# Weight splitting moved to ScalarE and an accumulating DMA, and the decode-token depthwise convolution rewritten as windowed products with reductions

A Trainium2 kernel in Tile, reviewed for correctness before it was run.

## The reference

~~~python
import jax, jax.numpy as jnp
from jax import lax
import numpy as np
D_MODEL = 1024
BATCH = 1
SEQ = 1024
DEPTH = 1
DEC_BATCH = 8
DEC_SEQ = 8
PAST_LEN = 8192
PAGE_SIZE = 128
N_META = 16
D_CONV = D_MODEL
D_POOL = D_MODEL
CONV_WIDTH = 31
POOL_WINDOWS = (2, 4, 8, 16)
N_POOL_GROUPS = len(POOL_WINDOWS)
POOL_GROUP = D_POOL // N_POOL_GROUPS
POOL_MAX = max(POOL_WINDOWS)
CONV_BUF = CONV_WIDTH - 1
POOL_BUF = POOL_MAX - 1
RMS_EPS = 1e-6
LN_EPS = 1e-5
SPLITS = (D_CONV, D_CONV, D_CONV, D_POOL, D_POOL, D_MODEL, D_MODEL)
D_IN = sum(SPLITS)
kernel_name = "gated_conformer_conv_multiscale_pool_decoder_step"
def rmsnorm(x, g):
    xf = x.astype(jnp.float32)
    y = xf * lax.rsqrt(jnp.mean(xf * xf, axis=-1, keepdims=True) + RMS_EPS)
    return (y * g.astype(jnp.float32)).astype(x.dtype)
def layernorm(x, g, b):
    xf = x.astype(jnp.float32)
    mu = jnp.mean(xf, axis=-1, keepdims=True)
    var = jnp.mean(jnp.square(xf - mu), axis=-1, keepdims=True)
    y = (xf - mu) * lax.rsqrt(var + LN_EPS)
    return (y * g.astype(jnp.float32) + b.astype(jnp.float32)).astype(x.dtype)
def causal_depthwise_conv(u, buf, w, b):
    ext = jnp.concatenate([buf.astype(u.dtype), u], axis=1)
    y = lax.conv_general_dilated(ext, w[:, None, :].astype(u.dtype), window_strides=(1,), padding='VALID',
                                 dimension_numbers=('NWC', 'WIO', 'NWC'), feature_group_count=u.shape[-1])
    return y + b.astype(u.dtype), ext[:, -CONV_BUF:]
def multiscale_pool(u, buf, start_pos):
    T = u.shape[1]
    ext = jnp.concatenate([buf.astype(u.dtype), u], axis=1)
    cs = jnp.cumsum(ext.astype(jnp.float32), axis=1)
    cs = jnp.pad(cs, ((0, 0), (1, 0), (0, 0)))
    hi = cs[:, POOL_BUF + 1:POOL_BUF + 1 + T]
    pos = start_pos + jnp.arange(T)
    outs = []
    for g, w in enumerate(POOL_WINDOWS):
        sl = slice(g * POOL_GROUP, (g + 1) * POOL_GROUP)
        lo = cs[:, POOL_BUF + 1 - w:POOL_BUF + 1 - w + T, sl]
        cnt = jnp.minimum(w, pos + 1).astype(jnp.float32)[None, :, None]
        outs.append((hi[..., sl] - lo) / cnt)
    mean = jnp.concatenate(outs, axis=-1)
    return (mean - u.astype(jnp.float32)).astype(u.dtype), ext[:, -POOL_BUF:]
def mixer_layer(x, buf_conv, buf_pool, start_pos, norm_g, w_in, conv_w, conv_b, ln_g, ln_b,
                w_conv_out, w_pool_mix, pool_scale, w_pool_out, w_out):
    h = rmsnorm(x, norm_g)
    z = jnp.einsum('btd,de->bte', h, w_in)
    idx = np.cumsum(SPLITS)[:-1].tolist()
    a_val, a_gate, a_silu, p_in, p_silu, g_a, g_b = jnp.split(z, idx, axis=-1)
    u = a_val * jax.nn.sigmoid(a_gate)
    c, new_conv = causal_depthwise_conv(u, buf_conv, conv_w, conv_b)
    c = jax.nn.silu(layernorm(c, ln_g, ln_b)) * jax.nn.silu(a_silu)
    br_a = jnp.einsum('btc,cd->btd', c, w_conv_out)
    pooled, new_pool = multiscale_pool(p_in, buf_pool, start_pos)
    B_, T_ = pooled.shape[:2]
    pg = pooled.reshape(B_, T_, N_POOL_GROUPS, POOL_GROUP)
    q = jnp.einsum('btgc,gce->btge', pg, w_pool_mix).reshape(B_, T_, D_POOL)
    q = q * pool_scale * jax.nn.silu(p_silu)
    br_b = jnp.einsum('btc,cd->btd', q, w_pool_out)
    merged = jax.nn.sigmoid(g_a) * br_a + jax.nn.sigmoid(g_b) * br_b
    return x + jnp.einsum('btd,de->bte', merged, w_out), new_conv, new_pool
def run_trunk(x, bufs_conv, bufs_pool, start_pos, norm_g, w_in, conv_w, conv_b, ln_g, ln_b,
              w_conv_out, w_pool_mix, pool_scale, w_pool_out, w_out, final_g):
    new_c, new_p = [], []
    for l in range(DEPTH):
        x, nc, npool = mixer_layer(x, bufs_conv[l], bufs_pool[l], start_pos, norm_g[l], w_in[l], conv_w[l],
                                   conv_b[l], ln_g[l], ln_b[l], w_conv_out[l], w_pool_mix[l], pool_scale[l],
                                   w_pool_out[l], w_out[l])
        new_c.append(nc)
        new_p.append(npool)
    return rmsnorm(x, final_g), jnp.stack(new_c), jnp.stack(new_p)
def setup_inputs(seed: int = 0) -> dict:
    key = jax.random.key(seed)
    ks = jax.random.split(key, 20)
    f32 = jnp.float32
    nrm = lambda k, s, sc: jax.random.normal(k, s, f32) * sc
    return {
        'x_prompt': nrm(ks[0], (BATCH, SEQ, D_MODEL), 1.0),
        'x_sample': nrm(ks[1], (DEC_BATCH, DEC_SEQ, D_MODEL), 1.0),
        'state_conv': nrm(ks[2], (DEPTH, DEC_BATCH, CONV_BUF, D_CONV), 0.5),
        'state_pool': nrm(ks[3], (DEPTH, DEC_BATCH, POOL_BUF, D_POOL), 1.0),
        'meta_tokens': nrm(ks[4], (N_META, D_MODEL), 1.0),
        'norm_g': 1.0 + nrm(ks[5], (DEPTH, D_MODEL), 0.1),
        'w_in': nrm(ks[6], (DEPTH, D_MODEL, D_IN), D_MODEL ** -0.5),
        'conv_w': nrm(ks[7], (DEPTH, CONV_WIDTH, D_CONV), CONV_WIDTH ** -0.5),
        'conv_b': nrm(ks[8], (DEPTH, D_CONV), 0.01),
        'ln_g': 1.0 + nrm(ks[9], (DEPTH, D_CONV), 0.1),
        'ln_b': nrm(ks[10], (DEPTH, D_CONV), 0.01),
        'w_conv_out': nrm(ks[11], (DEPTH, D_CONV, D_MODEL), D_CONV ** -0.5),
        'w_pool_mix': nrm(ks[12], (DEPTH, N_POOL_GROUPS, POOL_GROUP, POOL_GROUP), POOL_GROUP ** -0.5),
        'pool_scale': 1.0 + nrm(ks[13], (DEPTH, D_POOL), 0.1),
        'w_pool_out': nrm(ks[14], (DEPTH, D_POOL, D_MODEL), D_POOL ** -0.5),
        'w_out': nrm(ks[15], (DEPTH, D_MODEL, D_MODEL), D_MODEL ** -0.5),
        'final_g': 1.0 + nrm(ks[16], (D_MODEL,), 0.1),
    }
def reference(x_prompt, x_sample, state_conv, state_pool, meta_tokens, norm_g, w_in, conv_w, conv_b,
              ln_g, ln_b, w_conv_out, w_pool_mix, pool_scale, w_pool_out, w_out, final_g):
    B = x_prompt.shape[0]
    meta = jnp.broadcast_to(meta_tokens.astype(x_prompt.dtype)[None], (B, N_META, D_MODEL))
    xp = jnp.concatenate([meta, x_prompt], axis=1)
    zc = jnp.zeros((DEPTH, B, CONV_BUF, D_CONV), x_prompt.dtype)
    zp = jnp.zeros((DEPTH, B, POOL_BUF, D_POOL), x_prompt.dtype)
    yp, new_state_conv_prompt, new_state_pool_prompt = run_trunk(
        xp, zc, zp, 0, norm_g, w_in, conv_w, conv_b, ln_g, ln_b, w_conv_out, w_pool_mix,
        pool_scale, w_pool_out, w_out, final_g)
    y_prompt = yp[:, N_META:]
    y_sample, new_state_conv_sample, new_state_pool_sample = run_trunk(
        x_sample, state_conv, state_pool, PAST_LEN, norm_g, w_in, conv_w, conv_b, ln_g, ln_b,
        w_conv_out, w_pool_mix, pool_scale, w_pool_out, w_out, final_g)
    return (y_prompt, y_sample, new_state_conv_prompt, new_state_pool_prompt,
            new_state_conv_sample, new_state_pool_sample)
_drawn_inputs = setup_inputs
def setup_inputs(seed=0):
    import zlib
    import numpy as np
    out = dict(_drawn_inputs(seed))
    spreads = {}
    factors = {'conv_b': 8.0, 'ln_b': 30.904}
    for name, (base, spread) in spreads.items():
        noise = np.random.default_rng([zlib.crc32(name.encode()), seed]).standard_normal(out[name].shape)
        drawn = base * np.exp(spread * noise) if base else spread * noise
        out[name] = __import__('jax').numpy.asarray(drawn.astype(out[name].dtype))
    for name, factor in factors.items():
        out[name] = (out[name] * factor).astype(out[name].dtype)
    return out
~~~

## The kernel before

This version passed the check below.

~~~python
from contextlib import ExitStack, contextmanager
import concourse.bass as bass
import concourse.tile as tile
from concourse import mybir
from concourse._compat import with_exitstack
F32 = mybir.dt.float32
F32R = mybir.dt.float32r
AF = mybir.ActivationFunctionType
ALU = mybir.AluOpType
P = 128
D = 1024
NK = D // P
META = 16
SEQ = 1024
TP = META + SEQ
DB, DS = 8, 8
TS = DB * DS
TALL = TP + TS
N1 = TALL // 3
T2 = TALL - META
TP2 = SEQ
CW = 31
CB = CW - 1
PB = 15
CUT1 = (0, N1, 2 * N1, TALL)
CUT2 = (0, 364, 726, T2)
EW = CB + TP + DB * (CB + DS)
PW = TP + DB * (PB + DS)
WINDOWS = (2, 4, 8, 16)
RMS_EPS = 1e-6
LN_EPS = 1e-5
NSLOT = 38
CONV_LATER = 4000
WARM = 8
NX = 5
STATS_AT, SPREAD_AT = (2, 5), (2, 7)
ORDER = "c0 b0 c1 b1 b2 c2 b3 b4 c3 b5 b6 c4 b7 a0 c5 a1 a2 c6 a3 a4 c7 a5 a6 a7 s0 s1 s2"
VG, GG, SG, PG, PSG, GAG, GBG = (8 * i for i in range(7))
OFF_NG, OFF_CB, OFF_LG, OFF_LB, OFF_PS, OFF_CW = 0, 8, 16, 24, 32, 40
NPAR = 40 + NK * CW
@with_exitstack
def hybrid_trunk_kernel(
    ctx: ExitStack,
    tc: tile.TileContext,
    xT: bass.AP,
    xres: bass.AP,
    sconv: bass.AP,
    spool: bass.AP,
    par: bass.AP,
    fg: bass.AP,
    idn: bass.AP,
    w_in: bass.AP,
    w_co: bass.AP,
    w_mix: bass.AP,
    w_po: bass.AP,
    w_out: bass.AP,
    y_prompt: bass.AP,
    y_sample: bass.AP,
    o_cp: bass.AP,
    o_pp: bass.AP,
    o_cs: bass.AP,
    o_ps: bass.AP,
):
    nc = tc.nc
    act, dve, pe, pool, sp = nc.scalar, nc.vector, nc.tensor, nc.gpsimd, nc.sync
    const = ctx.enter_context(tc.tile_pool(name="const", bufs=1))
    wp = ctx.enter_context(tc.tile_pool(name="wp", bufs=3))
    sl = ctx.enter_context(tc.tile_pool(name="sl", bufs=NSLOT))
    sm = ctx.enter_context(tc.tile_pool(name="sm", bufs=2))
    dram = ctx.enter_context(tc.tile_pool(name="dram", bufs=1, space=bass.MemoryType.DRAM))
    ps3 = ctx.enter_context(tc.tile_pool(name="ps3", bufs=2, space=bass.MemoryType.PSUM))
    ps1 = ctx.enter_context(tc.tile_pool(name="ps1", bufs=2, space=bass.MemoryType.PSUM))
    def slot(name, n=T2, dt=F32):
        return sl.tile([P, n], dt, tag="slot", name=name, bufs=NSLOT, padded_shape=[P, TALL])
    def bank3(name):
        return ps3.tile([P, 3, 512], F32, tag="bank3", name=name)
    pv = const.tile([P, NPAR], F32, name="pv")
    ident = const.tile([P, P], F32, name="ident")
    ones = const.tile([P, P], F32, name="ones")
    pool.memset(ones, 1.0 / D)
    def col(off, i):
        return pv[:, off + i : off + i + 1]
    def split(dst_h, dst_l, src):
        act.copy(dst_h, src)
        dve.tensor_tensor(dst_l, src, dst_h.bitcast(F32), ALU.subtract)
    def load_w(src, name):
        raw = wp.tile([P, NK, P], F32, tag="raw", name=f"raw_{name}", bufs=2)
        h = wp.tile([P, NK, P], F32R, tag="wh", name=f"wh_{name}")
        l = wp.tile([P, NK, P], F32R, tag="wl", name=f"wl_{name}")
        sp.dma_start(out=raw, in_=src)
        def ready():
            split(h, l, raw)
            return h, l
        return ready
    def load_w_now(src, name):
        return load_w(src, name)()
    @contextmanager
    def later():
        keep = tc.cur_priority
        tc.cur_priority = keep + CONV_LATER
        yield
        tc.cur_priority = keep
    def gemm(out, w, xs, c0, cut, ns=range(3), nk=NK, m0=0, ks=None):
        wh, wl = w
        xh, xl = xs
        for k in ks or range(nk):
            for i, (a, b) in enumerate(((wh, xh), (wh, xl), (wl, xh))):
                for j in ns:
                    pe.matmul(
                        out[:, j, : cut[j + 1] - cut[j]],
                        a[:, k, m0 : m0 + P],
                        b[k][:, c0 + cut[j] : c0 + cut[j + 1]],
                        start=(k == 0 and i == 0),
                        stop=(k == nk - 1 and i == 2),
                    )
    def v3(ap, n):
        return ap.rearrange("p (a b) -> p a b", b=n)
    def pieces(ps, t):
        n, m = CUT2[1], CUT2[2] - CUT2[1]
        return (ps[:, 0, :n], t[:, :n]), (ps[:, 1:, :m], v3(t[:, n:], m))
    def refine(r, a, t):
        dve.tensor_tensor(t, r, r, ALU.mult)
        dve.scalar_tensor_tensor(t, t, -0.5, a, ALU.mult, ALU.mult)
        dve.scalar_tensor_tensor(r, t, 1.5, r, ALU.add, ALU.mult)
    def token_tiles(n):
        return [min(i * P, n - P) for i in range((n + P - 1) // P)]
    def root_stats(ssum, n, eps, name):
        tiles = token_tiles(n)
        nt = len(tiles)
        ps = ps1.tile([P, 512], F32, tag="ps1", name=f"pst_{name}")
        for i, lo in enumerate(tiles):
            pe.matmul(ps[:, 2 * i : 2 * i + 2], ssum[:, lo : lo + P], ones[:, :2], start=True, stop=True)
        a, r, t = (sm.tile([P, 2 * nt], F32, tag=f"ir{x}", name=f"ir{x}_{name}", bufs=1) for x in "art")
        dve.tensor_scalar(a, ps[:, : 2 * nt], eps, None, ALU.add)
        act.activation(r, a, AF.Sqrt)
        dve.reciprocal(r, r)
        refine(r, a, t)
        return r
    def spread(r, n, name):
        tiles = token_tiles(n)
        nt = len(tiles)
        out = slot(f"ir_{name}", n)
        for g in range(0, nt, 4):
            ps = ps1.tile([P, 512], F32, tag="ps1", name=f"pb_{name}{g}")
            part = tiles[g : g + 4]
            dg = slot(f"dg_{name}{g}", 4 * P)
            for i, lo in enumerate(part):
                d = dg[:, i * P : (i + 1) * P]
                dve.tensor_scalar(d, ident, r[:, 2 * (g + i) : 2 * (g + i) + 1], D, ALU.mult, ALU.mult)
                pe.matmul(ps[:, i * P : (i + 1) * P], ones, d, start=True, stop=True)
            if len(part) == 4:
                act.copy(out[:, part[0] : part[0] + 512], ps)
            else:
                for i, lo in enumerate(part):
                    act.copy(out[:, lo : lo + P], ps[:, i * P : (i + 1) * P])
        return out
    xs = [slot(f"x{k}", TALL) for k in range(NK)]
    xg = tuple([slot(f"xg{s}{k}", TALL, F32R) for k in range(NK)] for s in "hl")
    tri = [slice(j * N1, (j + 1) * N1) for j in range(3)]
    def load_x(j, ks):
        for k in ks:
            sp.dma_start(out=xs[k][:, tri[j]], in_=xT[k, :, tri[j]])
    def scale_x(j, ks):
        c = tri[j]
        for k in ks:
            h, l = xg[0][k][:, c], xg[1][k][:, c]
            act.mul(h, xs[k][:, c], col(OFF_NG, k))
            dve.scalar_tensor_tensor(l, xs[k][:, c], col(OFF_NG, k), h.bitcast(F32), ALU.mult, ALU.subtract)
    warm = ps1.tile([P, 512], F32, tag="ps1", name="warm")
    for _ in range(WARM):
        pe.matmul(warm[:, :P], ones, ones, start=True, stop=True)
    xsum = slot("xsum", TALL)
    w_raw = [wp.tile([P, NK, P], F32, tag="raw", name=f"raw_p{i}", bufs=2) for i in range(2)]
    w_first = [tuple(wp.tile([P, NK, P], F32R, tag=f"w{s}", name=f"w{s}_p{i}") for s in "hl") for i in range(2)]
    cuts = ((0, 1), (1, 2), (2, 4), (4, NK))
    sp.dma_start(out=pv, in_=par)
    for lo, hi in cuts:
        sp.dma_start(out=w_raw[0][:, lo:hi], in_=w_in[PG][:, lo:hi])
        load_x(0, (lo,))
        sp.dma_start(out=w_raw[1][:, lo:hi], in_=w_in[PG + 1][:, lo:hi])
        load_x(0, range(lo + 1, hi))
    load_x(1, range(NK))
    load_x(2, range(NK))
    sp.dma_start(out=ident, in_=idn)
    load_w2 = load_w(w_in[PG + 2], "p2")
    out_first = [bank3(f"pp{j}") for j in range(2)]
    raws = []
    def keep_raw(j, ps):
        raw = slot(f"rawp{j}", TALL)
        act.copy(v3(raw, N1), ps[:, :, :N1])
        raws.append(raw)
    with tc.manual_schedule(engines={act.engine, dve.engine}):
        for lo, hi in cuts:
            for i in range(2):
                split(w_first[i][0][:, lo:hi], w_first[i][1][:, lo:hi], w_raw[i][:, lo:hi])
                if i == 0:
                    scale_x(0, (lo,))
            scale_x(0, range(lo + 1, hi))
        scale_x(1, range(NK))
        scale_x(2, range(NK))
        w = load_w2()
        for k in range(NK):
            for i in range(2):
                gemm(out_first[i], w_first[i], xg, 0, CUT1, ns=(0,), ks=(k,))
        for j in (1, 2):
            for i in range(2):
                gemm(out_first[i], w_first[i], xg, 0, CUT1, ns=(j,))
        act.activation(xsum, xs[0], AF.Square)
        for k in range(1, NK):
            sq = slot(f"xsq{k}", TALL)
            act.activation(sq, xs[k], AF.Square)
            dve.tensor_tensor(xsum, xsum, sq, ALU.add)
            if k == 4:
                keep_raw(0, out_first[0])
        keep_raw(1, out_first[1])
    out_raw = {}
    with tc.manual_schedule(engines={pe.engine}):
        for j in range(2, NX):
            if j > 2:
                w = load_w_now(w_in[PG + j], f"p{j}")
            out_raw[j] = bank3(f"pp{j}")
            for k in range(NK):
                if (j, k) == STATS_AT:
                    r = root_stats(xsum, TALL, RMS_EPS, "x")
                if (j, k) == SPREAD_AT:
                    rms = spread(r, TALL, "x")
                gemm(out_raw[j], w, xg, 0, CUT1, ks=(k,))
            if j < NX - 1:
                keep_raw(j, out_raw[j])
    hx = ([], [])
    for k in range(NK):
        dve.scalar_tensor_tensor(xs[k], xs[k], col(OFF_NG, k), rms, ALU.mult, ALU.mult)
        h, l = slot(f"hh{k}", TALL, F32R), slot(f"hl{k}", TALL, F32R)
        split(h, l, xs[k])
        hx[0].append(h)
        hx[1].append(l)
    keep_raw(NX - 1, out_raw[NX - 1])
    q = ([], [])
    st = ctx.enter_context(ExitStack())
    stp = st.enter_context(tc.tile_pool(name="stp", bufs=2))
    def pool_in(j, ps, pooled):
        e = stp.tile([P, PW], F32, tag="pe", name=f"pe{j}")
        es = e[:, TP:].rearrange("p (b t) -> p b t", t=PB + DS)
        stg = stp.tile([P, DB, PB], F32, tag="pst", name=f"pst{j}")
        sp.dma_start(out=stg, in_=spool[j])
        pool.tensor_copy(es[:, :, :PB], stg)
        if j < NX:
            dve.tensor_tensor(e[:, :TP], raws[j][:, :TP], rms[:, :TP], ALU.mult)
            dve.tensor_tensor(es[:, :, PB:], v3(raws[j][:, TP:], DS), v3(rms[:, TP:], DS), ALU.mult)
        else:
            act.copy(v3(e[:, : 2 * N1], N1), ps[:, :2, :N1])
            act.copy(e[:, 2 * N1 : TP], ps[:, 2, : TP - 2 * N1])
            act.copy(es[:, :, PB:], v3(ps[:, 2, TP - 2 * N1 : N1], DS))
        sp.dma_start(out=o_pp[j], in_=e[:, TP - PB : TP])
        sp.dma_start(out=o_ps[j], in_=es[:, :, DS:])
        w = WINDOWS[j // 2]
        s, d = e, 1
        while d < w:
            s2 = stp.tile([P, PW], F32, tag="pwin", name=f"pw{j}_{d}")
            lo = 2 * d - 1
            dve.tensor_tensor(s2[:, lo:], s[:, lo:], s[:, lo - d : PW - d], ALU.add)
            s, d = s2, 2 * d
        dst = slot(f"pool{j}")
        ss_ = s[:, TP:].rearrange("p (b t) -> p b t", t=PB + DS)
        dve.scalar_tensor_tensor(dst[:, :TP2], s[:, META:TP], 1.0 / w, e[:, META:TP], ALU.mult, ALU.subtract)
        dve.scalar_tensor_tensor(v3(dst[:, TP2:], DS), ss_[:, :, PB:], 1.0 / w, es[:, :, PB:], ALU.mult, ALU.subtract)
        h, l = slot(f"poolh{j}", dt=F32R), slot(f"pooll{j}", dt=F32R)
        split(h, l, dst)
        pooled[0].append(h)
        pooled[1].append(l)
    def pool_group(g):
        pooled = ([], [])
        for j in (2 * g, 2 * g + 1):
            ps = None
            if j >= NX:
                w = load_w_now(w_in[PG + j], f"p{j}")
                ps = bank3(f"pp{j}")
                gemm(ps, w, hx, 0, CUT1)
            pool_in(j, ps, pooled)
        return pooled
    def pool_gates(g):
        gates = []
        for j in (2 * g, 2 * g + 1):
            w = load_w_now(w_in[PSG + j], f"ps{j}")
            ps = bank3(f"pps{j}")
            gemm(ps, w, hx, META, CUT2)
            gate = slot(f"gate{j}")
            for p, c in pieces(ps, gate):
                act.activation(c, p, AF.Silu)
            gates.append(gate)
        return gates
    def pool_mix(g, pooled, gates):
        mraw = wp.tile([P, 2, 2 * P], F32, tag="raw", name=f"mraw{g}", bufs=2)
        sp.dma_start(out=mraw, in_=w_mix[g])
        wm = [wp.tile([P, 2, 2 * P], F32R, tag=f"m{x}", name=f"m{x}{g}", bufs=1) for x in "hl"]
        split(wm[0], wm[1], mraw)
        for i, gate in enumerate(gates):
            j = 2 * g + i
            ps = bank3(f"pmix{j}")
            gemm(ps, wm, pooled, 0, CUT2, nk=2, m0=i * P)
            for p, c in pieces(ps, gate):
                dve.scalar_tensor_tensor(c, p, col(OFF_PS, j), c, ALU.mult, ALU.mult)
            h, l = slot(f"qh{j}", dt=F32R), slot(f"ql{j}", dt=F32R)
            split(h, l, gate)
            q[0].append(h)
            q[1].append(l)
    for g in range(4):
        pooled = pool_group(g)
        pool_mix(g, pooled, pool_gates(g))
    st.close()
    stc = ctx.enter_context(tc.tile_pool(name="stc", bufs=2))
    d_sga = dram.tile([NK, P, T2], F32, name="d_sga")
    d_tb = dram.tile([NK, P, T2], F32, name="d_tb")
    conv = []
    csum = []
    def conv_chunk(i, e):
        es = e[:, CB + TP :].rearrange("p (b t) -> p b t", t=CB + DS)
        c = slot(f"c{i}")
        cp, cs = c[:, :TP2], v3(c[:, TP2:], DS)
        for k in range(CW):
            wk = col(OFF_CW, i * CW + k)
            sp_, ss_ = e[:, META + k : TP + k], es[:, :, k : k + DS]
            if k == 0:
                act.activation(cp, sp_, AF.Identity, bias=col(OFF_CB, i), scale=wk)
                act.activation(cs, ss_, AF.Identity, bias=col(OFF_CB, i), scale=wk)
            else:
                dve.scalar_tensor_tensor(cp, sp_, wk, cp, ALU.mult, ALU.add)
                dve.scalar_tensor_tensor(cs, ss_, wk, cs, ALU.mult, ALU.add)
        conv.append(c)
    def conv_sum(lo, hi):
        for i in range(lo, hi):
            if i == 1:
                csum.append(slot("csum"))
                dve.tensor_tensor(csum[0], conv[0], conv[1], ALU.add)
            elif i > 1:
                dve.tensor_tensor(csum[0], csum[0], conv[i], ALU.add)
    def glu(i):
        w = load_w_now(w_in[GG + i], f"g{i}")
        ps = bank3(f"pg{i}")
        gemm(ps, w, hx, 0, CUT1)
        sg = slot(f"sg{i}", TALL)
        act.activation(v3(sg, N1), ps[:, :, :N1], AF.Sigmoid)
        w = load_w_now(w_in[VG + i], f"v{i}")
        ps = bank3(f"pv{i}")
        gemm(ps, w, hx, 0, CUT1)
        e = stc.tile([P, EW], F32, tag="ce", name=f"ce{i}")
        es = e[:, CB + TP :].rearrange("p (b t) -> p b t", t=CB + DS)
        stg = stc.tile([P, DB, CB], F32, tag="cst", name=f"cst{i}")
        sp.dma_start(out=stg, in_=sconv[i])
        pool.memset(e[:, :CB], 0.0)
        pool.tensor_copy(es[:, :, :CB], stg)
        dve.tensor_tensor(v3(e[:, CB : CB + 2 * N1], N1), ps[:, :2, :N1], v3(sg[:, : 2 * N1], N1), ALU.mult)
        dve.tensor_tensor(e[:, CB + 2 * N1 : CB + TP], ps[:, 2, : TP - 2 * N1], sg[:, 2 * N1 : TP], ALU.mult)
        dve.tensor_tensor(es[:, :, CB:], v3(ps[:, 2, TP - 2 * N1 : N1], DS), v3(sg[:, TP:], DS), ALU.mult)
        sp.dma_start(out=o_cp[i], in_=e[:, TP : TP + CB])
        sp.dma_start(out=o_cs[i], in_=es[:, :, DS:])
        with later():
            conv_chunk(i, e)
            if i >= 5:
                conv_sum(0 if i == 5 else i, i + 1)
    def gate_block(d, base, name):
        w = load_w_now(w_in[base + d], f"{name}{d}")
        ps = bank3(f"p{name}{d}")
        gemm(ps, w, hx, META, CUT2)
        o = slot(f"{name}o{d}")
        for p, c in pieces(ps, o):
            act.activation(c, p, AF.Sigmoid)
        return o
    def branch_b(d):
        o = gate_block(d, GBG, "gb")
        w = load_w_now(w_po[d], f"po{d}")
        ps = bank3(f"ppo{d}")
        gemm(ps, w, q, 0, CUT2)
        for p, c in pieces(ps, o):
            dve.tensor_tensor(c, p, c, ALU.mult)
        act.dma_start(out=d_tb[d], in_=o)
    def gate_a(d):
        act.dma_start(out=d_sga[d], in_=gate_block(d, GAG, "ga"))
    sa = []
    def silu_path(i):
        w = load_w_now(w_in[SG + i], f"s{i}")
        ps = bank3(f"psl{i}")
        gemm(ps, w, hx, META, CUT2)
        o = slot(f"sa{i}")
        for p, c in pieces(ps, o):
            act.activation(c, p, AF.Silu)
        sa.append(o)
    steps = {"c": glu, "b": branch_b, "a": gate_a, "s": silu_path}
    for step in ORDER.split():
        steps[step[0]](int(step[1]))
    ps = bank3("pmean")
    for j in range(3):
        c = slice(CUT2[j], CUT2[j + 1])
        pe.matmul(ps[:, j, : CUT2[j + 1] - CUT2[j]], ones, csum[0][:, c], start=True, stop=True)
    mean = slot("mean")
    for p, c in pieces(ps, mean):
        act.copy(c, p)
    vsum = slot("vsum")
    for i in range(NK):
        dve.tensor_tensor(conv[i], conv[i], mean, ALU.subtract)
        if i == 0:
            act.activation(vsum, conv[i], AF.Square)
        else:
            sq = slot(f"csq{i}")
            act.activation(sq, conv[i], AF.Square)
            dve.tensor_tensor(vsum, vsum, sq, ALU.add)
    for i in range(3, 5):
        silu_path(i)
    rstd = spread(root_stats(vsum, T2, LN_EPS, "c"), T2, "c")
    cx = ([], [])
    def branch_a(i):
        dve.tensor_tensor(conv[i], conv[i], rstd, ALU.mult)
        act.activation(conv[i], conv[i], AF.Silu, bias=col(OFF_LB, i), scale=col(OFF_LG, i))
        dve.tensor_tensor(conv[i], conv[i], sa[i], ALU.mult)
        h, l = slot(f"cxh{i}", dt=F32R), slot(f"cxl{i}", dt=F32R)
        split(h, l, conv[i])
        cx[0].append(h)
        cx[1].append(l)
    for i in range(5, NK):
        branch_a(2 * i - 10)
        branch_a(2 * i - 9)
        silu_path(i)
    branch_a(6)
    branch_a(7)
    mx = ([], [])
    for d in range(NK):
        w = load_w_now(w_co[d], f"co{d}")
        t, ga = slot(f"t{d}"), slot(f"lga{d}")
        sp.dma_start(out=t, in_=d_tb[d])
        sp.dma_start(out=ga, in_=d_sga[d])
        ps = bank3(f"pco{d}")
        gemm(ps, w, cx, 0, CUT2)
        for p, c in pieces(ps, ga):
            dve.tensor_tensor(c, p, c, ALU.mult)
        dve.tensor_tensor(ga, ga, t, ALU.add)
        h, l = slot(f"mxh{d}", dt=F32R), slot(f"mxl{d}", dt=F32R)
        split(h, l, ga)
        mx[0].append(h)
        mx[1].append(l)
    wo = ([], [])
    for k in range(NK):
        raw = wp.tile([P, D], F32, tag="raw", name=f"raw_wo{k}", bufs=2)
        sp.dma_start(out=raw, in_=w_out[k])
        if k < 3:
            h = wp.tile([P, D], F32R, tag="wh", name=f"wh_wo{k}")
            l = wp.tile([P, D], F32R, tag="wl", name=f"wl_wo{k}")
        else:
            h, l = slot(f"woh{k}", D, F32R), slot(f"wol{k}", D, F32R)
        split(h, l, raw)
        wo[0].append(h)
        wo[1].append(l)
    fgb = slot("fgb", D)
    sp.dma_start(out=fgb, in_=fg.to_broadcast([P, D]))
    def finish(xr, halves, dst, name):
        s4 = sm.tile([P, 5], F32, tag="s4", name=f"s4_{name}")
        rows = xr.shape[0]
        r, t, a0, a1, a = (s4[:rows, x : x + 1] for x in range(5))
        sq = slot(f"sq{name}", D)
        for ns, add in halves:
            add()
            c = slice(ns[0] * 512, ns[-1] * 512 + 512)
            act.activation(sq[:rows, c], xr[:, c], AF.Square, accum_out=a1 if ns[0] else a0)
            if ns[0] == 0:
                dve.tensor_scalar(a, a0, 1.0 / D, RMS_EPS, ALU.mult, ALU.add)
            else:
                dve.scalar_tensor_tensor(a, a1, 1.0 / D, a, ALU.mult, ALU.add)
            dve.tensor_tensor(xr[:, c], xr[:, c], fgb[:rows, c], ALU.mult)
        act.activation(r, a, AF.Sqrt)
        dve.reciprocal(r, r)
        refine(r, a, t)
        for ns, _ in halves:
            c = slice(ns[0] * 512, ns[-1] * 512 + 512)
            dve.tensor_scalar(xr[:, c], xr[:, c], r, None, ALU.mult)
            sp.dma_start(out=dst[:, c], in_=xr[:, c])
    def project(ps, passes, ns):
        for k in range(NK):
            for s, (x, w) in enumerate(passes):
                for n in ns:
                    pe.matmul(
                        ps[:, n - ns[0], :],
                        x(k),
                        w[k][:, n * 512 : (n + 1) * 512],
                        start=(k == 0 and s == 0),
                        stop=(k == NK - 1 and s == len(passes) - 1),
                    )
    def prompt_tile(i, parts):
        lo = i * P
        xr = slot(f"xr{i}", D)
        sp.dma_start(out=xr, in_=xres[i * P : i * P + P])
        h, l = (lambda k, m=m: m[k][:, lo : lo + P] for m in mx)
        def part(ns):
            def add():
                ps = bank3(f"pwo{i}_{ns[0]}")
                project(ps, ((h, wo[0]), (h, wo[1]), (l, wo[0])), ns)
                c = slice(ns[0] * 512, ns[-1] * 512 + 512)
                dve.tensor_tensor(v3(xr[:, c], 512), ps[:, : len(ns), :], v3(xr[:, c], 512), ALU.add)
            return ns, add
        finish(xr, [part(ns) for ns in parts], y_prompt[i * P : (i + 1) * P], f"{i}")
    both = slot("both", D, F32R)
    for k in range(NK):
        for s in range(2):
            act.copy(both[:, k * P + s * TS : k * P + (s + 1) * TS], mx[s][k][:, TP2:].bitcast(F32))
    def sample_tile():
        xr = slot("xrs", D)
        sp.dma_start(out=xr[:TS], in_=xres[SEQ:])
        ps = bank3("pwos")
        low = slot("low", D)
        hl = lambda k: both[:, k * P : (k + 1) * P]
        def add():
            project(ps, ((hl, wo[0]), (hl, wo[1])), range(2))
            act.copy(v3(low[:TS], 512), ps[TS:, :2, :])
            dve.tensor_tensor(v3(xr[:TS], 512), ps[:TS, :2, :], v3(xr[:TS], 512), ALU.add)
            dve.tensor_tensor(xr[:TS], xr[:TS], low[:TS], ALU.add)
        finish(xr[:TS], [(range(2), add)], y_sample, "s")
    for i in range(8):
        if i == 4:
            sample_tile()
        prompt_tile(i, (range(2),) if i < 7 else ((0,), (1,)))
_INS = ["xT", "xres", "sconv", "spool", "par", "fg", "idn", "w_in", "w_co", "w_mix", "w_po", "w_out"]
_OUTS = [(SEQ, D), (TS, D), (NK, P, CB), (NK, P, PB), (NK, P, DB, CB), (NK, P, DB, PB)]
def kernel(**inputs):
    import numpy as np
    import concourse.bacc as bacc
    from concourse.bass_utils import run_bass_kernel_spmd
    g = {k: np.asarray(v) for k, v in inputs.items()}
    def blocks(w):
        return np.ascontiguousarray(w.reshape(NK, P, -1, P).transpose(2, 1, 0, 3))
    def cols(v):
        return v.reshape(NK, P).T
    toks = np.concatenate([g["x_prompt"][0], g["x_sample"].reshape(TS, D)], axis=0)
    x_all = np.concatenate([g["meta_tokens"], toks], axis=0)
    data = {
        "xT": np.ascontiguousarray(x_all.T).reshape(NK, P, TALL),
        "xres": np.ascontiguousarray(toks),
        "sconv": np.ascontiguousarray(g["state_conv"][0].reshape(DB, CB, NK, P).transpose(2, 3, 0, 1)),
        "spool": np.ascontiguousarray(g["state_pool"][0].reshape(DB, PB, NK, P).transpose(2, 3, 0, 1)),
        "par": np.ascontiguousarray(
            np.concatenate(
                [
                    cols(g["norm_g"][0]),
                    cols(g["conv_b"][0]),
                    cols(g["ln_g"][0]),
                    cols(g["ln_b"][0]),
                    cols(g["pool_scale"][0]),
                    g["conv_w"][0].reshape(CW, NK, P).transpose(2, 1, 0).reshape(P, NK * CW),
                ],
                axis=1,
            )
        ),
        "fg": np.ascontiguousarray(g["final_g"].reshape(1, D)),
        "idn": np.eye(P, dtype=np.float32),
        "w_in": blocks(g["w_in"][0]),
        "w_co": blocks(g["w_conv_out"][0]),
        "w_mix": np.ascontiguousarray(g["w_pool_mix"][0].reshape(4, 2, P, 2 * P).transpose(0, 2, 1, 3)),
        "w_po": blocks(g["w_pool_out"][0]),
        "w_out": np.ascontiguousarray(g["w_out"][0]).reshape(NK, P, D),
    }
    nc = bacc.Bacc("TRN2", target_bir_lowering=False, num_devices=1, dynamic_dma_scratch_size=1024)
    arrays, args = {}, []
    for name in _INS:
        a = data[name]
        arrays[f"in_{name}"] = a
        args.append(nc.dram_tensor(f"in_{name}", a.shape, mybir.dt.from_np(a.dtype), kind="ExternalInput").ap())
    for i, shape in enumerate(_OUTS):
        args.append(nc.dram_tensor(f"out_{i}", shape, F32, kind="ExternalOutput").ap())
    with tile.TileContext(nc) as tc:
        hybrid_trunk_kernel(tc, *args)
    r = run_bass_kernel_spmd(nc, [arrays], core_ids=[0]).results[0]
    o = [np.asarray(r[f"out_{i}"]) for i in range(len(_OUTS))]
    return (
        o[0].reshape(1, SEQ, D),
        o[1].reshape(DB, DS, D),
        np.ascontiguousarray(o[2].transpose(2, 0, 1)).reshape(1, 1, CB, D),
        np.ascontiguousarray(o[3].transpose(2, 0, 1)).reshape(1, 1, PB, D),
        np.ascontiguousarray(o[4].transpose(2, 3, 0, 1)).reshape(1, DB, CB, D),
        np.ascontiguousarray(o[5].transpose(2, 3, 0, 1)).reshape(1, DB, PB, D),
    )
~~~

## The change

The change takes work off VectorE. For weights, the low half of the float32r split is now built as minus the high half on ScalarE, and a GpSimd-issued DMA adds the raw fp32 weight onto it. For the 64 decode tokens, the 31 short multiply-add steps per channel block become eight products over a sliding-window view and two innermost-axis reductions, and ScalarE adds the bias. The prompt convolution and all activation splits stay as they were.

~~~diff
--- before.py
+++ after.py
@@ -6,8 +6,9 @@
 F32 = mybir.dt.float32
 F32R = mybir.dt.float32r
 AF = mybir.ActivationFunctionType
 ALU = mybir.AluOpType
+AX = mybir.AxisListType
 P = 128
 D = 1024
 NK = D // P
 META = 16
@@ -82,15 +83,19 @@
         return pv[:, off + i : off + i + 1]
     def split(dst_h, dst_l, src):
         act.copy(dst_h, src)
         dve.tensor_tensor(dst_l, src, dst_h.bitcast(F32), ALU.subtract)
+    def split_w(dst_h, dst_l, src):
+        act.copy(dst_h, src)
+        act.mul(dst_l, dst_h.bitcast(F32), -1.0)
+        pool.dma_start(out=dst_l, in_=src, accum_op=ALU.add)
     def load_w(src, name):
         raw = wp.tile([P, NK, P], F32, tag="raw", name=f"raw_{name}", bufs=2)
         h = wp.tile([P, NK, P], F32R, tag="wh", name=f"wh_{name}")
         l = wp.tile([P, NK, P], F32R, tag="wl", name=f"wl_{name}")
         sp.dma_start(out=raw, in_=src)
         def ready():
-            split(h, l, raw)
+            split_w(h, l, raw)
             return h, l
         return ready
     def load_w_now(src, name):
         return load_w(src, name)()
@@ -292,9 +297,9 @@
     def pool_mix(g, pooled, gates):
         mraw = wp.tile([P, 2, 2 * P], F32, tag="raw", name=f"mraw{g}", bufs=2)
         sp.dma_start(out=mraw, in_=w_mix[g])
         wm = [wp.tile([P, 2, 2 * P], F32R, tag=f"m{x}", name=f"m{x}{g}", bufs=1) for x in "hl"]
-        split(wm[0], wm[1], mraw)
+        split_w(wm[0], wm[1], mraw)
         for i, gate in enumerate(gates):
             j = 2 * g + i
             ps = bank3(f"pmix{j}")
             gemm(ps, wm, pooled, 0, CUT2, nk=2, m0=i * P)
@@ -318,15 +323,23 @@
         c = slot(f"c{i}")
         cp, cs = c[:, :TP2], v3(c[:, TP2:], DS)
         for k in range(CW):
             wk = col(OFF_CW, i * CW + k)
-            sp_, ss_ = e[:, META + k : TP + k], es[:, :, k : k + DS]
+            sp_ = e[:, META + k : TP + k]
             if k == 0:
                 act.activation(cp, sp_, AF.Identity, bias=col(OFF_CB, i), scale=wk)
-                act.activation(cs, ss_, AF.Identity, bias=col(OFF_CB, i), scale=wk)
             else:
                 dve.scalar_tensor_tensor(cp, sp_, wk, cp, ALU.mult, ALU.add)
-                dve.scalar_tensor_tensor(cs, ss_, wk, cs, ALU.mult, ALU.add)
+        wk = pv[:, OFF_CW + i * CW : OFF_CW + (i + 1) * CW].unsqueeze(1).to_broadcast([P, DS, CW])
+        for b in range(DB):
+            if b % 4 == 0:
+                tap = slot(f"tap{i}{b}", 4 * DS * CW).rearrange("p (b t k) -> p b t k", b=4, t=DS)
+            src = es[:, b, : DS + CW - 1]
+            win = bass.AP(src.tensor, src.offset, [src.ap[0], [1, DS], [1, CW]])
+            dve.tensor_tensor(tap[:, b % 4], win, wk, ALU.mult)
+            if b % 4 == 3:
+                dve.tensor_reduce(cs[:, b - 3 : b + 1], tap, AX.X, ALU.add)
+        act.activation(cs, cs, AF.Identity, bias=col(OFF_CB, i))
         conv.append(c)
     def conv_sum(lo, hi):
         for i in range(lo, hi):
             if i == 1:
@@ -445,9 +458,9 @@
             h = wp.tile([P, D], F32R, tag="wh", name=f"wh_wo{k}")
             l = wp.tile([P, D], F32R, tag="wl", name=f"wl_wo{k}")
         else:
             h, l = slot(f"woh{k}", D, F32R), slot(f"wol{k}", D, F32R)
-        split(h, l, raw)
+        split_w(h, l, raw)
         wo[0].append(h)
         wo[1].append(l)
     fgb = slot("fgb", D)
     sp.dma_start(out=fgb, in_=fg.to_broadcast([P, D]))
~~~

## The check

The check is the build for the chip, then a run in the instruction-level simulator with its race detector on. The run must end, and the outputs must be finite and agree with the reference within bounds. The ways it can end:

A. it passes
B. a data race: two accesses to the same memory (SBUF, PSUM or DRAM) that nothing orders, a PSUM bank conflict among them
C. a semaphore race: a wait that different increments can meet, or an increment or clear that is not ordered with a wait and can change what the wait sees
D. deadlock or hang: instructions wait on each other for ever, whether the build finds the cycle, the simulator stops, or the run times out
E. NaN or inf turns up in an output or on the way
F. wrong values: finite, but they differ from the reference by more than the check allows
G. a read of memory that was never written or still holds another tile's data, or an access out of bounds
H. the build refuses the kernel: no space, an operand or instruction that the hardware rules do not allow, or a check of the builder such as low-precision accumulation
I. the chip stops the program with an error

## The review, before the run

**Low weight half (`split_w`).**
- ScalarE writes `dst_h` and then `act.mul(dst_l, dst_h.bitcast(F32), -1.0)`. `pool.dma_start(out=dst_l, in_=src, accum_op=ALU.add)` reads `src`, and reads and writes `dst_l`.
- The matmuls read `dst_l` afterwards. All are tile accesses, so Tile orders mul, DMA and matmul, and holds the `raw` slot until the DMA has landed.
- Negating a value already rounded to float32r is exact, and `src - h` is exact in fp32. The result equals the old low half if the addition precedes the rounding to float32r.
- If the fp32 source were rounded to float32r first, `dst_l` would become zero and only the high half of the weight would survive.

**Engine and dtype of that DMA.** The Trainium skill's "DMA: Bandwidth & Descriptors" allows both accumulation and casting only on the GpSimd path, and counts any float32r destination as a cast. This DMA does both at once on the right engine. No page rules the combination out, and none shows it. This is the place that deserves the least trust.

**Descriptor scratch.** The kernel has `dynamic_dma_scratch_size=1024`, and the version before issued no GpSimd DMA.
- At 16 bytes per descriptor that is 64 entries per ring.
- On the write side, a `[128, 1024]` fp32 transfer with contiguous 4 KiB rows needs 8 data descriptors plus one for completion per engine, which fits.
- If the `[NK, P]` dims were not merged, that side would be 64 data descriptors plus one, just over.
- A row has 1024 elements, under the 2048-element limit for accumulation.

**Manual scheduling.** `w = load_w2()` runs where ScalarE and VectorE keep program order. It now adds two ScalarE instructions and one Pool DMA. No later ScalarE instruction in that block waits on the DMA, so no cycle arises. `w_first` still uses `split`.

**Slots (38).**
- At the start of the conv phase `hx` and `q` hold 32.
- The tightest point is `c4` before `b7`: 32 plus c0 to c4 is 37, and `tap40` makes 38.
- `tap44` can take the slot of `sg4`, of `gbo6` or of `tap40` once its reduce is done. None of these releases needs a tile that comes later in the tag.
- `gbo7` then makes 38 again, and after `b7` the 16 `q` slots go free.
- First writes in code order make later gates wait for the taps. That costs time and closes no cycle.

**SBUF space.** Unchanged, since `tap` is 4·8·31 = 992 elements in a 1104-element slot.

**Window view.** `es[:, b, : DS + CW - 1]` covers 38 elements, the full `CB + DS` row.
- The pattern `[1, DS], [1, CW]` reaches 7 + 30 = 37, inside the row. Dim 0 keeps the tensor's partition step, and the later steps stay in the partition.
- Element (t, k) is `es[b, t + k]`, the same pairing as the old `es[:, :, k : k + DS]`.
- The view keeps `src.tensor`, so accesses to `e` should still be tracked and the two-buffer `ce` tag held until the products finish.
- All 38 elements are written, by `pool.tensor_copy` and the gated multiply.

**Weights view.** `par` stores taps as `[P, NK, CW]`, so the slice at `OFF_CW + i * CW` with a zero step over t is right. Both SBUF inputs start at partition 0, so the quadrant hang in the Trainium skill's "VectorE: DVE Perf Modes" does not apply.

**Reduction.** The `[P, 4, 8, 31]` input reduces over X to `cs[:, b - 3 : b + 1]`, which is `[P, 4, 8]`, in fp32. Indices b = 3 and 7 cover all eight rows. The bias is added once, after both reductions. Only the summation order changes. The positional order `AX.X, ALU.add` is assumed to match the builder.

**PSUM.** Allocation and matmul flags are untouched. Six banks in `ps3` plus two in `ps1` make eight.

**NaN.** No new division, root or unwritten read appears.

Chances: A 0.56, B 0.04, C 0.01, D 0.06, E 0.01, F 0.08, G 0.04, H 0.18, I 0.02.

Forecast: A

## The result

The version passed the check. It also gave the right result on a Trainium2 chip.

## Which parts matter

Each of these was run through the same check:

- the change without its part at lines 92 to 92 (from `split(h, l, raw)`) of the kernel before: passed the check

## Why

**The low weight half.** `split_w` makes three writes in a chain. ScalarE writes `dst_h`, then `act.mul(dst_l, dst_h.bitcast(F32), -1.0)`, then `pool.dma_start(out=dst_l, in_=src, accum_op=ALU.add)` reads and rewrites `dst_l`. All three name pool tiles, so Tile derives the waits: the DMA waits for the multiply, and the matmuls on the low half wait for the DMA. The `raw` slot, with `bufs=2`, is held until the DMA has read it.

Negation adds no rounding, so `src` plus `dst_l` gives the same difference that `split` formed on VectorE.

Issuing the DMA from `pool` is essential. The Trainium skill's "DMA: Bandwidth & Descriptors" ties accumulation and casts to the GpSimd path. The same call on `sp` would fall under that build-time rule (not run). An accumulate that ran before the multiply would be overwritten, leaving minus the high half as the correction (not run).

One run restores `split(h, l, raw)` in `load_w` and keeps the rest of the change. It passed, as did the full change. So the two forms are interchangeable for this check at that call. The other calls, in `pool_mix` and for `w_out`, were in both passing runs.

**The window view.** `EW` is 30 + 1040 + 8·38 = 1374. Each sequence owns 38 columns. `[src.ap[0], [1, DS], [1, CW]]` reaches offset 7 + 30 = 37, the last column of its own row. For b = 7 the last column is 30 + 1040 + 266 + 37 = 1373, the last of the tile.

Dim 0 keeps the tensor's own partition step, and later steps stay in the row. Element (t, k) is column t + k, as in the old `es[:, :, k : k + DS]`. A start one column later would read the next sequence's state, and for b = 7 would run past the tile (not run).

**Taps and reduction.** `pv` stores 31 taps per block side by side, so the slice of `CW` columns broadcast over `DS` matches the window. One `tap` tile holds 4·8·31 = 992 elements in a slot of 1104. `b % 4 == 3` is true at b = 3 and b = 7, so the reductions write rows 0–3 and 4–7 of `cs`. The bias is added once, after both. Adding it inside the `if` over all of `cs` would read unwritten rows at b = 3 (not run).

**Slots.** `hx` and `q` hold 32 slots until the matmuls of `b7` have read `q`. Just before `c4` is first written, 36 are held with `c0` to `c3`, and `gbo6` and `sg4` may fill 38. Those two are freed by work earlier in code order: the store to `d_tb` and the multiplies into `e`. Then `c4` and `tap40` make 38, and `tap44` can take the slot of `tap40` after its reduction, which comes before the first write of `tap44` in the code. Every waiter stands later than its holder, and the build found no cycle.

**Not settled.** The bounds of the check are not given, so a pass does not prove that the DMA adds before it rounds to float32r. How the DMA scratch is filled is not shown either, only that it suffices. No run isolates the convolution rewrite.

## On a chip

The chip run is reported as right, so what stays open is behaviour in other runs and timings, above all the accumulating DMA. Nothing holds the destination bytes between its read and its write, so correctness rests on the waits that Tile places around `dst_l`. The order of addition and rounding inside that DMA is not shown by the two passes or by the chip run.

## The review in hindsight

The forecast was right. The step that carried most weight was the ordering of `split_w`: multiply, then DMA, then matmul, all on tracked tiles, with the DMA on the GpSimd queue. The bounds of the window view were worked out with 7 + 30 = 37 and closed the read-past-row suspicion.

There are two real flaws. The slot paragraph says "`tap44` can take the slot of `sg4`, of `gbo6` or of `tap40`", right after counting 32 plus `c0` to `c4` plus `tap40` as 38. In that state `sg4` and `gbo6` hold no slot any more, so of the three only `tap40` can free one. The conclusion survives, because the reduction that frees `tap40` precedes the first write of `tap44`.

The scratch estimate turns `dynamic_dma_scratch_size=1024` into 64 entries. The 16-byte descriptor size is documented, but the unit of that parameter is not, and the unmerged case, "64 data descriptors plus one, just over", was left open. The build and both runs close the question of space, not the arithmetic.

## What to carry to other kernels

When a subtraction is replaced by a negated copy plus an accumulating DMA, check that the DMA is issued from GpSimd and that the copy, the DMA and the readers all go through tracked tiles, because the accumulate does not protect its destination by itself. When a sliding window is built by hand with overlapping steps, compute the largest offset and compare it with the row, since later dims run on inside the partition. When a new temporary joins a shared slot tag, count the holders at the fullest point and check, for each waiter, that some holder is freed by code that stands before it.
